# A change to a kernel

A Trainium2 kernel in raw Bass. Each change is traced through the code before it is run; then its result is given, and at the end why.

## The inputs

From the reference program:

~~~python
D_MODEL = 1024
BATCH = 1
SEQ = 512
DEPTH = 1
CHUNK = 64
D_MIX = D_MODEL
ATTN_HEADS = 8
ATTN_KV_HEADS = 2
HEAD_DIM = 64
ATTN_GROUP = ATTN_HEADS // ATTN_KV_HEADS
WINDOW = 128
WIN_CHUNKS = WINDOW // CHUNK
BAND = (WIN_CHUNKS + 1) * CHUNK
D_ATTN = ATTN_HEADS * HEAD_DIM
D_KV = ATTN_KV_HEADS * HEAD_DIM
POOL_WINDOWS = (2, 4, 8, 16)
POOL_GROUPS = len(POOL_WINDOWS)
D_POOL = D_MIX - D_ATTN
POOL_GROUP_DIM = D_POOL // POOL_GROUPS
D_IN = D_ATTN + 2 * D_KV + D_POOL
REL_BUCKETS = 32
REL_MAX_DIST = 128
PEER_KEYS = 128
PEER_EXPERTS = PEER_KEYS * PEER_KEYS
PEER_HEADS = 8
PEER_TOPK = 16
PEER_QDIM = 256
PEER_HALF = PEER_QDIM // 2
PEER_TOKEN_BLOCK = 128
EPS = 1e-6
NEG_INF = -1e30
DEPTH_2 = 2
GRID_W = 64
CTX_LEN = 256
N_MIXERS = 4
NORM_EPS = 1e-6
ROPE_THETA = 10000.0
BLOCK = 128
NEG_INF_2 = -1e30
DIFF_HEADS = D_MODEL // (2 * HEAD_DIM)
DIFF_V_DIM = 2 * HEAD_DIM
DIFF_QK_WIDTH = 2 * DIFF_HEADS * HEAD_DIM
DIFF_V_WIDTH = DIFF_HEADS * DIFF_V_DIM
def setup_inputs(seed=0):
    out = dict(first_inputs(seed))
    for name, value in second_inputs(seed + 1).items():
        if name != "x":
            out[name + "_2"] = value
    return out
def setup_inputs(seed=0):
    import zlib
    import numpy as np
    out = dict(_drawn_inputs(seed))
    spreads = {}
    factors = {'norm1_g': 4.196,
     'q_norm_g': 8.0,
     'k_norm_g': 8.0,
     'attn_sinks': 8.0,
     'pool_scale': 4.859,
     'norm2_g': 49.881,
     'norm2_2': 10.149,
     'diff_q_norm_2': 8.0,
     'diff_k_norm_2': 8.0,
     'diff_lam_q1_2': 64.0,
     'diff_lam_k1_2': 64.0,
     'diff_lam_q2_2': 200.0,
     'diff_lam_k2_2': 8.0,
     'diff_subln_2': 40.296,
     'rel_bias': 3.129,
     'sc_w_in_2': 3.597,
     'sc_conv_w_2': 3.606,
     'sc_w_out_2': 3.606}
    for name, (base, spread) in spreads.items():
        noise = np.random.default_rng([zlib.crc32(name.encode()), seed]).standard_normal(out[name].shape)
        drawn = base * np.exp(spread * noise) if base else spread * noise
        out[name] = jnp.asarray(drawn.astype(out[name].dtype))
    for name, factor in factors.items():
        out[name] = (out[name] * factor).astype(out[name].dtype)
    return out
~~~

## The kernel

This version passes the check below. Parts that the changes do not touch are left out, as marked.

~~~python
from contextlib import ExitStack
import numpy as np
import concourse.bass as bass
from concourse import mybir
F32 = mybir.dt.float32
F32R = mybir.dt.float32r
I32 = mybir.dt.int32
U32 = mybir.dt.uint32
ACT = mybir.ActivationFunctionType
ALU = mybir.AluOpType
AX_X = mybir.AxisListType.X
P = 128
D = 1024
DC = D // P
T = 512
TT = T // P
TC = 256
KEYS = T + TC
KTS = KEYS // P
# ... lines 20 to 23 left out
HEADS = 8
BAND = 256
REL = 384
POOL_WINDOWS = (2, 4, 8, 16)
PEER_HEADS = 8
TOPK = 16
# ... lines 30 to 36 left out
U_WQ = U_WOUT + DC
U_PEER = U_WQ + 2 * PEER_HEADS
GROUP = P // 2
GROUPS = P // GROUP
U_VALUES = U_PEER + P
U_DIFF = U_PEER + 2 * P
U_WO = U_DIFF + 3 * DC
FF_UNITS = 3 * FF_TILES
# ... lines 45 to 48 left out
N_UNITS = U_FF1 + FF_UNITS
RING = 8
# ... lines 51 to 53 left out
SECTIONS = 12
ADA_SLOTS = 4
ADA_FROM = 2
LOW_FROM = 24
# ... lines 58 to 63 left out
BUNCH = 4
SPAN = 8
ROWS = 4
PICKS = 16
# ... lines 68 to 73 stand in the diff
        out[name] = (at, width)
        at += width
    return out, (at + 15) // 16 * 16
PAR, N_PAR = columns([("norm1", 8), ("norm2", 8), ("qg", 1), ("kg", 1), ("pool_scale", 4), ("sinks", 8),
                      ("n1", 16), ("n2", 16), ("dq", 1), ("dk", 1), ("subln", 1), ("ada_b", 96),
                      ("c", 8), ("cc", 8), ("conv", 24), ("lam", 256), ("rel_bias", 8)])
CON, N_CON = columns([("ident", 128), ("blocks", 128), ("ones", 128), ("rot", 128), ("iota", 128),
                      ("one", 1), ("eps", 1), ("epsd", 1), ("inv", 64), ("pair", 4),
# ... lines 82 to 93 stand in the diff
    with ExitStack() as ctx:
        size = (nc.sbuf_bytes_remaining - 128) // 64 * 64
        base = (nc.sbuf_base + 63) // 64 * 64
        ctx.enter_context(nc.sbuf_tensor("arena", [P, size // 4], F32, align_bytes=64))
        def at(name, off, shape, dt=F32):
            assert off + int(np.prod(shape[1:])) * 4 <= size, (name, off, size)
            return nc.alloc_sbuf_tensor_at(name, shape, dt, offset=base + int(off))
# ... lines 101 to 105 left out
        hi = at("unit_hi", 0, [P, RING, D], F32R)
        lo = at("unit_lo", 32 * KB, [P, RING, D], F32R)
        raw = at("unit_raw", 32 * KB, [P, RING, D])
        stage = at("stage", 64 * KB, [P, 2, BUNCH, T])
        X = 80 * KB
        x = at("x", X, [P, DC, T])
        R0 = X + 16 * KB
        hn_hi = at("hn_hi", R0, [P, DC, T], F32R)
        hn_lo = at("hn_lo", R0 + 16 * KB, [P, DC, T], F32R)
        R1 = R0 + 32 * KB
        mix_hi = at("mix_hi", R1, [P, DC, T], F32R)
        mix_lo = at("mix_lo", R1 + 16 * KB, [P, DC, T], F32R)
        R2 = R1 + 32 * KB
        END = (size - 4 * (N_PAR + N_CON + 192 + 128)) // 64 * 64 - 64
        par = at("par", END, [P, N_PAR])
        con = at("con", END + 4 * N_PAR, [P, N_CON])
        modraw = at("modraw", END + 4 * (N_PAR + N_CON), [P, SECTIONS, 16])
        gmod = at("gmod", END + 4 * (N_PAR + N_CON + 192), [P, 128])
        NT = END // 64 * 64 - 12 * KB
        sq = at("sq", NT, [P, 2, T])
        std = at("std", NT + 4 * KB, [P, T])
# ... lines 127 to 131 left out
        bias = at("swa_bias", 64 * KB, [P, HEADS, BAND])
# ... lines 133 to 179 left out
        gp_hi = at("gp_hi", R2, [P, 4, T], F32R)
        gp_lo = at("gp_lo", R2 + 8 * KB, [P, 4, T], F32R)
        gp = at("gp", R2 + 16 * KB, [P, 4, T])
        gel = at("gel", R2 + 16 * KB, [P, 2, T])
# ... lines 184 to 199 stand in the diff
        stats = at("stats", small, [P, 2, 2, 4])
        lamt = at("lamt", small + 128, [P, 72])
        onorm = at("out_norm", small + 512, [P, 3, HEADS, TT])
        Od = [at(f"Od{h}", (R0 + 24 * KB if h < 4 else R2 + 25 * KB) + 2 * KB * h, [P, T]) for h in range(HEADS)]
# ... lines 204 to 206 left out
        ps = ctx.enter_context(nc.psum_tensor("ps", [P, 8, 512], F32))
        def pc(name, a=0, n=None):
            o, w = PAR[name]
            return par[:, o + a:o + a + (w - a if n is None else n)]
# ... lines 211 to 213 left out
        ident, blocks, ones, rot, iota = (cc(n) for n in ("ident", "blocks", "ones", "rot", "iota"))
        eps, epsd = cc("eps"), cc("epsd")
        def mod(layer, section):
            s = 6 * layer + section
            return modraw[:, s, 0:8]
        def gain(k):
            return gmod[:, 8 * k:8 * k + 8]
# ... lines 221 to 232 stand in the diff
            four = ps[:, 0:4, :] if t else ps[:, 4:8, :]
            return four.rearrange("p b n -> p (b n)").rearrange("p (h k) -> p h k", h=HEADS)
# ... lines 235 to 243 left out
        hi_ready, lo_ready, unit_used = sem("hi_ready"), sem("lo_ready"), sem("unit_used")
# ... lines 245 to 254 left out
        x_done = sem("x_done")
        out_stored = sem("out_stored")
        sq_ready = sem("sq_ready")
        sq_added = sem("sq_added")
        mean_ready = sem("mean_ready")
# ... lines 260 to 264 left out
        hn_ready = sem("hn_ready")
# ... lines 266 to 269 left out
        hn_hi_ready = sem("hn_hi_ready")
# ... lines 271 to 287 left out
        y_full = sem("y_full")
# ... lines 289 to 291 left out
        hd_done = sem("hd_done")
        hd_bs = sem("hd_bs")
        hd_n = sem("hd_n")
        hd_ev = sem("hd_ev")
        hd_rot = sem("hd_rot")
        v_done, v_ev = sem("v_done"), sem("v_ev")
# ... lines 298 to 311 left out
        std_ready = sem("std_ready")
        nrm_ready = sem("nrm_ready")
# ... lines 314 to 328 left out
        x_spilled = sem("x_spilled")
        x_back = sem("x_back")
        cs_in = sem("cs_in")
        ctx_in_sem = sem("ctx_in_sem")
        sc_c = sem("sc_c")
        sc_cu = sem("sc_cu")
        mod_ready = sem("mod_ready")
        gains_ready = sem("gains_ready")
# ... lines 337 to 345 left out
        a_stored = [sem("a_stored0"), sem("a_stored1")]
# ... lines 347 to 349 left out
        X_PEER = DC
        X_WO = X_PEER + DC
        X_FF0 = X_WO + DC
        X_SCO = X_FF0 + DC * (FF_TILES // 2)
        X_FF1 = X_SCO + DC
        X_ALL = X_FF1 + DC * (FF_TILES // 2)
# ... lines 356 to 367 stand in the diff
                sp.dma_start(raw[:, s], src).then_inc(landed[s], 16)
            def load_range(a, b):
                n = max(0, (b - a) // RING)
                if n >= 2:
                    with sp.Fori(0, n) as i:
                        for k in range(RING):
                            load_unit(a + k, per=RING, i=i)
                    a += n * RING
                for u in range(a, b):
                    load_unit(u)
            sp.dma_start(par[:, :], params).then_inc(params_in, 16)
            load_unit(0)
            sp.dma_start(con[:, :], consts).then_inc(consts_in, 16)
            for c in range(DC):
                sp.dma_start(x[:, c], x_in[:, c]).then_inc(x_loaded[c], 16)
            for u in range(1, RING):
                load_unit(u)
            sp.dma_start(con2[:, :], consts2).then_inc(con2_in, 16)
            sp.dma_start(poolw[:, :, :], pool_w).then_inc(con2_in, 16)
            load_range(RING, U_WIN + 15)
            sp.wait_ge(rel_stored, 16)
# ... lines 389 to 391 left out
            sp.wait_ge(zero_made, 1)
# ... lines 393 to 397 left out
            def load_ada(m):
                sp.wait_ge(ada_used, m + 1)
                sp.dma_start(araw[m % ADA_SLOTS][:, :], ada_w[m]).then_inc(ada_landed[m % ADA_SLOTS], 16)
            sp.wait_ge(half_ready, 2 * DC)
            sp.wait_ge(sc_ready, 2 * PEER_HEADS)
            sp.sem_inc(ada_used, ADA_SLOTS)
            for m in range(ADA_SLOTS):
# ... lines 405 to 414 stand in the diff
            sp.wait_ge(out_stored, 16 * DC)
        @block.gpsimd
        def _(pool):
            def low_part(u, per=0, i=None):
                pool.wait_ge(hi_ready, u + 1 if i is None else i * per + (u + 1))
                for part in range(4):
                    cols = slice(part * (D // 4), (part + 1) * (D // 4))
# ... lines 422 to 475 left out
        def _(pe):
            mm = nc.tensor.matmul
            def unit_chunk(u, c):
                s, cols = u % RING, slice(c * P, (c + 1) * P)
                return hi[:, s, cols], lo[:, s, cols]
            def mm3(dst, wh, wl, ah, al, start, stop):
                mm(dst, wh, ah, start=start, stop=False)
                mm(dst, wh, al, start=False, stop=False)
                return mm(dst, wl, ah, start=False, stop=stop)
            def unit_in(u, per=0, i=None):
                made, n = lo_ready, u + 1
                if U_PEER + LOW_FROM <= u < U_DIFF + LAG:
                    made, n = value_lo_ready, u + 1 - (U_PEER + LOW_FROM)
                elif u >= U_DIFF + LAG:
                    n -= U_DIFF + LAG - (U_PEER + LOW_FROM)
                pe.wait_ge(made, n if i is None else i * per + n)
            def project(u, dst, ah, al, per=0, i=None, ready=None):
                unit_in(u, per, i)
                for c in range(DC):
                    if ready is not None:
                        pe.wait_ge(ready[0], ready[1] + c + 1)
                    wh, wl = unit_chunk(u, c)
                    last = mm3(dst, wh, wl, ah[:, c], al[:, c], c == 0, c == DC - 1)
                last.then_inc(unit_used, 1)
            def norm(k):
                W = NORMS[k][1]
                pe.wait_ge(sq_added, (DC - 1) * (WHOLE[k] + 1))
                mm(ps[:, SQUARES_BANK[k], :W], ones, std[:, :W], start=True, stop=True).then_inc(mean_ready, 1)
# ... lines 504 to 571 left out
            for n in range(10):
# ... lines 573 to 577 left out
                else:
                    band_scores(0)
                    unit_in(u)
                    for t in range(TT):
                        tok = slice(t * P, (t + 1) * P)
                        for c in range(DC):
                            wh, wl = unit_chunk(u, c)
# ... lines 585 to 645 left out
            pe.wait_ge(cact_ready, 1)
            for u in range(P):
# ... lines 648 to 653 stand in the diff
                if 0 <= m < SECTIONS * DC:
                    ada_step(m)
            def value_unit(v, i=None, first=False, final=False):
# ... lines 657 to 670 stand in the diff
                        last.then_inc(y_full, 1)
                    elif m == DC - 1:
                        last.then_inc(unit_used, 1)
            pe.wait_ge(ada_turned, SECTIONS)
# ... lines 675 to 678 left out
                    value_unit(RING + v, i)
            for v in range(P - RING, P):
# ... lines 681 to 687 stand in the diff
                    pe.wait_ge(hd_done, m - 1)
                last = mm(ps[:, 4 + m % 2, :], blocks, nb[:, m % 2, 0:T], start=True, stop=True)
                if m < DC:
                    last = mm(ps[:, 6 + m % 2, 0:TC], blocks, nb[:, m % 2, T:KEYS], start=True, stop=True)
                last.then_inc(hd_bs, 1)
            def rotate(m):
                pe.wait_ge(hd_n, m + 1)
                src = Kd[:, m, 0:T] if m < DC else Qd[:, m - DC, :]
                mm(ps[:, 4 + m % 2, :], rot, src, start=True, stop=True).then_inc(hd_rot, 1)
            def behind_unit(s):
                squares, turned = behind(s)
                if squares is not None:
# ... lines 700 to 760 stand in the diff
            def at_scores(a):
                h, qt = a // TT, a % TT
                for m in range(2):
                    if a:
                        pe.wait_ge(at_exp, 3 * (a - 1) + m + 1)
                    rows = slice(64 * ((h + m) % 2), 64 * ((h + m) % 2) + 64)
                    for keys in (slice(0, T), slice(T, KEYS)):
                        last = mm(SD[m][:, keys], Qd[rows, 4 * m + h // 2, qt * P:(qt + 1) * P],
                                  Kd[rows, 4 * m + h // 2, keys], start=True, stop=True)
                    last.then_inc(at_s, 1)
            def at_transpose(a):
# ... lines 772 to 774 left out
                for k in range(KTS):
                    cols = slice(k * P, (k + 1) * P)
# ... lines 777 to 795 left out
            def at_spread(h, bank=7):
                pe.wait_ge(at_inv, h // 2 + 1)
                if h and bank == 7:
                    pe.wait_ge(at_on, h)
                for t in range(TT):
# ... lines 801 to 813 stand in the diff
                    at_scores(a + 2)
                at_transpose(a)
# ... lines 816 to 830 left out
            def feed_forward(L, U, x0):
# ... lines 832 to 838 left out
                def down(g, u, i=None):
                    n = f0 + 2 * (g + 1)
                    pe.wait_ge(ff_p, n if i is None else i * 8 + n)
                    for m in range(DC):
                        n = x0 + DC * g + m - 3
                        pe.wait_ge(x_done, n if i is None else i * (4 * DC) + n)
                        for k in range(2):
                            if m == 0:
                                unit_in(u + k, 24, i)
                            wh, wl = unit_chunk(u + k, m)
# ... lines 849 to 875 left out
        def _(act):
            activation = nc.scalar.activation
            def split_hi(u, per=0, i=None):
# ... lines 879 to 882 left out
                else:
                    act.wait_ge(landed[u % RING], i * (16 * per // RING) + 16 * (u // RING + 1))
                activation(hi[:, u % RING], raw[:, u % RING], ACT.Copy).then_inc(hi_ready, 1)
            def used(u, per=0, i=None):
                act.wait_ge(unit_used, u + 1 if i is None else i * per + (u + 1))
            def square(k, c):
# ... lines 889 to 899 stand in the diff
                    for c in range(DC):
                        square(k, c)
                activation(rstd[:, 0:1], eps, ACT.Sqrt)
                act.wait_ge(mean_ready, WHOLE[k] + 1)
                if ahead:
                    split_hi(ahead[0])
                activation(std[:, :W], ps[:, SQUARES_BANK[k], :W], ACT.Sqrt, bias=eps, scale=P / D).then_inc(std_ready, 1)
                for c in range(DC):
                    act.wait_ge(nrm_ready, DC * (WHOLE[k] - 1) + c + 1)
                    if shift is None:
                        activation(dst[:, c], nrm[:, c % 2, :W], ACT.Copy).then_inc(hn_hi_ready, 1)
                    else:
                        activation(dst[:, c], nrm[:, c % 2, :W], ACT.Identity,
                                   bias=shift[:, c:c + 1]).then_inc(hn_hi_ready, 1)
                    if c % 2 == 0 and c // 2 + 1 < len(ahead):
                        split_hi(ahead[c // 2 + 1])
# ... lines 916 to 928 left out
            def seam_high(k, h, c):
# ... lines 930 to 933 left out
                else:
                    activation(hn_hi[:, c, HALVES[h]], seam_nrm(c), ACT.Identity,
                               bias=shift[:, c:c + 1]).then_inc(half_hi, 1)
# ... lines 937 to 1053 left out
            def gelu(u):
                used(U_PEER + u)
                g = u // BUNCH
                if u % BUNCH == 0 and g >= 2:
                    act.wait_ge(a_stored[g % 2], 16 * (g // 2))
                activation(stage[:, g % 2, u % BUNCH], ps[:, u % 4, :], ACT.Gelu).then_inc(gel_done, 1)
                split_hi(U_PEER + u + AHEAD)
                if u % BUNCH == BUNCH - 1:
                    act.wait_ge(gel_done, u + 1)
                    act.dma_start(act_dram[BUNCH * g:BUNCH * (g + 1)].rearrange("u j t -> j u t"),
                                  stage[:, g % 2]).then_inc(a_stored[g % 2], 16)
# ... lines 1065 to 1072 left out
            for u in range(P):
                gelu(u)
                if u in EXP_AT:
# ... lines 1076 to 1086 stand in the diff
                        load_gates(g)
                        load_acts(g)
            def value_hi(v, i=None, gates=None, acts=None):
                act.wait_ge(w_chain, v + 1 if i is None else i * (2 * RING) + (v + 1))
                activation(gp_hi[:, v % 4, 0:DENSE], gp[:, v % 4, 0:DENSE], ACT.Copy).then_inc(p_hi_ready, 1)
                if acts == 2 and i is None:
                    for s in a_stored:
                        act.wait_ge(s, 16 * (P // BUNCH // 2))
                if acts is not None:
                    load_acts(acts, i)
# ... lines 1097 to 1104 stand in the diff
            for v in range(P - RING, P):
                value_hi(v, acts=P // BUNCH - 1 if v == P - RING else None)
# ... lines 1107 to 1121 stand in the diff
                whole = slice(0, P)
                low, high = slice(0, P // 2), slice(P // 2, P)
                moves = [(whole, whole)] if n < DC // 2 else [(low, high), (high, low)]
# ... lines 1125 to 1136 stand in the diff
                last = activation(nb[:, m % 2, 0:T], ps[:, 4 + m % 2, :], ACT.Sqrt, bias=eps, scale=P / HD)
                if m < DC:
                    last = activation(nb[:, m % 2, T:KEYS], ps[:, 6 + m % 2, 0:TC], ACT.Sqrt, bias=eps, scale=P / HD)
                last.then_inc(hd_std, 1)
            def behind_unit(s):
                if behind(s)[0] is not None:
                    head_std(behind(s)[0])
                split_hi(U_DIFF + s + AHEAD)
            for n in range(DC):
# ... lines 1146 to 1173 stand in the diff
                    act.wait_ge(at_m, 3 * a + m + 1)
                    activation(Ed[a % 3][:, m, :], SD[m], ACT.Exp, bias=stats[:, a % 2, m, 0:1],
                               accum_out=stats[:, a % 2, m, 2:3]).then_inc(at_exp, 1)
            def at_second(a):
                act.wait_ge(at_m, 3 * a + 3)
                activation(Ed[a % 3][:, 1, :], Ed[a % 3][:, 1, :], ACT.Copy, scale=stats[:, a % 2, 1, 3:4])\
                    .then_inc(at_exp, 1)
            def at_copy(h):
                act.wait_ge(at_pv, h + 1)
                activation(Od[h][:, :], ps[:, 6, :], ACT.Copy).then_inc(at_o, 1)
            def at_roots(h):
# ... lines 1185 to 1193 stand in the diff
                    at_exps(a + 2)
                if h and qt == 3:
# ... lines 1196 to 1199 left out
                activation(PTd[h % 2][:, :, qt * P:(qt + 1) * P], TD.rearrange("p (k q) -> p k q", q=P),
                           ACT.Copy).then_inc(at_pt, 1)
# ... lines 1202 to 1205 left out
                if a == 2:
                    act.dma_start(x[:, 3:DC], x_dram[:, 3:DC]).then_inc(x_back, 16)
                if a == N_AT - 2:
                    act.dma_start(x[:, 0:3], x_dram[:, 0:3]).then_inc(x_back, 16)
# ... lines 1210 to 1258 left out
        def _(dve):
            V = nc.vector
            chain = [0]
            def link(ins):
                chain[0] += 1
                ins.then_inc(dve_done, 1)
                dve.wait_ge(dve_done, chain[0])
            def square_sum(k, c):
                W = NORMS[k][1]
                dve.wait_ge(sq_ready, DC * WHOLE[k] + c + 1)
                if c > 1:
                    dve.wait_ge(sq_added, (DC - 1) * WHOLE[k] + c - 1)
                V.tensor_tensor(std[:, :W], std[:, :W], sq[:, c % 2, :W], ALU.add).then_inc(sq_added, 1)
# ... lines 1272 to 1486 left out
            key_lows = [LOW_FROM]
            def lows(n):
                for u in range(key_lows[0], min(key_lows[0] + n, P + LAG)):
                    unit_low(U_PEER + u)
                    s, after = (u - ADA_FROM - DC) // DC, (u - ADA_FROM - DC) % DC
                    if after == 5 and 2 <= s < SECTIONS:
                        turn(s)
                key_lows[0] += n
            def select(t, between):
# ... lines 1496 to 1533 left out
                to = gate if t else mine[:, :].rearrange("p (h k) -> p h k", k=TOPK)
                link(V.tensor_tensor(to, gate, gsm[:, 1, :].unsqueeze(2).broadcast_to([P, PEER_HEADS, TOPK]), ALU.mult))
            def join_gates(t, first_low):
                V.tensor_copy(gsum[:, t - 1, 0:TOPK], sel[:, t, 2, 0:TOPK])
                for h in range(1, PEER_HEADS):
# ... lines 1539 to 1545 left out
                    if h >= first_low:
                        lows(1)
# ... lines 1548 to 1553 stand in the diff
            select(2, 0)
            turn(1)
            join_gates(2, 5)
            select(3, 2)
            join_gates(3, 1)
# ... lines 1559 to 1565 stand in the diff
                if n == 0:
                    dve.wait_ge(g_loaded[s % 2], 16 * (s // 2 + 1))
                if k == 0:
                    dve.wait_ge(a_loaded[g % 2], 16 * (g // 2 + 1))
                if v >= 4:
                    dve.wait_ge(unit_used, U_VALUES + v - 3)
# ... lines 1572 to 1574 left out
            def value_lo(v):
                dve.wait_ge(p_hi_ready, v + 1)
                V.tensor_tensor(gp_lo[:, v % 4, 0:DENSE], gp[:, v % 4, 0:DENSE], gp_hi[:, v % 4, 0:DENSE].bitcast(F32),
                                ALU.subtract).then_inc(p_ready, 1)
            def weigh_picks(b):
                cols = slice(PICKS * b, PICKS * (b + 1))
                dve.wait_ge(picks_in[b], 16 * PICKS)
                link(V.tensor_tensor(picked[:, cols], picked[:, cols], mine[:, cols], ALU.mult))
            def add_row(k):
# ... lines 1584 to 1588 left out
                else:
                    dve.wait_ge(row_added, k)
                    last = V.scalar_tensor_tensor(own[:, :], vrows[:, k % ROWS, :], picked[:, k:k + 1], own[:, :],
                                                  ALU.mult, ALU.add)
# ... lines 1593 to 1622 stand in the diff
                link(V.reduce_sum(lamt[:, HD + v:HD + v + 1], lamt[:, 0:HD], AX_X))
            V.tensor_scalar(gain(8)[:, 0:1], pc("dq"), HD ** -0.5, None, ALU.mult)
            V.tensor_scalar(gain(7), pc("subln").broadcast_to([P, DC]), (1.0 - LAM_INIT) * DOWN ** 0.5, None, ALU.mult)\
                .then_inc(lam_s, 1)
            dve.wait_ge(lam_s, 1)
            def head_norm(m):
                W, dst = (KEYS, Kd[:, m]) if m < DC else (T, Qd[:, m - DC])
                dve.wait_ge(hd_std, m + 1)
                link(V.reciprocal(nb[:, m % 2, 0:W], nb[:, m % 2, 0:W]))
                dve.wait_ge(hd_ev, m + 1)
                V.scalar_tensor_tensor(dst, dst, pc("dk") if m < DC else gain(8)[:, 0:1], nb[:, m % 2, 0:W], ALU.mult,
                                       ALU.mult).then_inc(hd_n, 1)
            def rope(m):
                dst = Kd[:, m, 0:T] if m < DC else Qd[:, m - DC, :]
                dve.wait_ge(hd_rot, m + 1)
                if m:
                    dve.wait_ge(hd_done, m)
                V.tensor_tensor(rtmp[:, :], ps[:, 4 + m % 2, :], cs[:, 1], ALU.mult)
                link(V.tensor_tensor(dst, dst, cs[:, 0], ALU.mult))
                V.tensor_tensor(dst, dst, rtmp[:, :], ALU.add).then_inc(hd_done, 1)
            SD = [ps[:, 2 * m:2 * m + 2, :].rearrange("p b n -> p (b n)")[:, 0:KEYS] for m in range(2)]
            def at_max(a, m):
# ... lines 1645 to 1658 stand in the diff
            N_AT = TT * HEADS
            def at_parts(a):
# ... lines 1661 to 1664 left out
            def at_combine(a):
                dve.wait_ge(at_exp, 3 * a + 3)
                V.scalar_tensor_tensor(Ed[a % 3][:, 0, :], Ed[a % 3][:, 0, :], stats[:, a % 2, 0, 3:4],
                                       Ed[a % 3][:, 1, :], ALU.mult, ALU.add).then_inc(at_p, 1)
# ... lines 1669 to 1830 left out
    rows, cols = np.arange(T) // 64, np.arange(T) % 64
# ... lines 1832 to 1842 left out
    xs = nc.dram_tensor("x_dram", (P, DC, T), F32, kind="Internal").ap()
# ... lines 1844 to 1879 left out
    w_units = np.concatenate(parts)
# ... lines 1881 to 1919 left out
~~~

## The check

Each version is built for the chip and then run in the instruction-level simulator with its race detector on. The run must end, and the outputs must be finite and agree with the reference within bounds. A version can fail by a data race, a semaphore race, a deadlock, NaN or inf, wrong values, a read of memory that it has not written, or a refusal by the build. The simulator fills memory that was never written with NaN and refuses most reads of bytes that still belong to an earlier tile.

## Change 1, to the kernel above

~~~diff
--- before.py
+++ after.py
@@ -68,6 +68,9 @@
 LAG = AHEAD - 1
 FIRST_ROW = 11
 LAST_ROW = 125
+CTX_LOAD = 106
+CTX_SQUARE = 109
+FINAL = (6, 7, 0, 1, 2, 3, 4, 5)
 def columns(widths):
     at, out = 0, {}
     for name, width in widths:
@@ -82,12 +85,7 @@
                       ("fold", G), ("token", 1)])
 CON2, N_CON2 = columns([("onehot", REL), ("band", BAND)])
 def behind(s):
-    kind, n = s // DC, s % DC
-    if kind == 0:
-        return (n - 1 if n >= 1 else None), (n - 2 if n >= 2 else None)
-    if kind == 1:
-        return (DC - 1 if n == 0 else None), (DC - 2 + n if n < 2 else None)
-    return (DC + n - 1 if n >= 1 else None), (DC + n - 2 if n >= 2 else None)
+    return (s - 1 if 1 <= s <= 2 * DC else None), (s - 2 if 2 <= s < 2 * DC + 2 else None)
 def build_program(nc, w_units, x_in, ctx_in, params, consts, consts2, trig, pool_w, subkeys, ada_w, out,
                   rel_dram, gate_dram, act_dram, x_dram):
     KB = 1024
@@ -184,16 +182,20 @@
         pf = at("pf", R2 + 20 * KB, [P, 2, T])
         pp_hi = at("pp_hi", R1, [P, 2, 4, T], F32R)
         pp_lo = at("pp_lo", R1 + 16 * KB, [P, 2, 4, T], F32R)
-        cT = at("cT", R2, [P, DC, TC])
-        cn_hi = at("cn_hi", R1, [P, DC, TC], F32R)
-        cn_lo = at("cn_lo", R1 + 8 * KB, [P, DC, TC], F32R)
+        cfirst = at("context_first", R1, [P, DC, TC])
+        csq = at("context_squares", R1 + 8 * KB, [P, DC, TC])
+        crstd = at("context_rstd", R2 + 28 * KB, [P, TC])
+        cnrm = at("context_nrm", R0 + 24 * KB, [P, DC, TC])
+        cT = at("cT", 64 * KB, [P, DC, TC])
+        cn_hi = at("cn_hi", 72 * KB, [P, DC, TC], F32R)
+        cn_lo = at("cn_lo", 64 * KB, [P, DC, TC], F32R)
         Kd = at("Kd", R2, [P, DC, KEYS])
         Vd = [at(f"Vd{h}", (R1 + 16 * KB if h < 5 else R2 + 9 * KB) + 3 * KB * h, [P, KTS, P]) for h in range(HEADS)]
         Qd = at("Qd", R1, [P, DC, T])
         cs = at("cs", X, [P, 2, T])
         nb = at("nb", X + 4 * KB, [P, 2, KEYS])
         rtmp = at("rtmp", X + 10 * KB, [P, T])
-        Ed = [at(f"Ed{k}", off, [P, 2, KEYS]) for k, off in enumerate((R0, R0 + 6 * KB, X))]
+        Ed = [at(f"Ed{k}", off, [P, 2, KEYS]) for k, off in enumerate((X, R0, R0 + 6 * KB))]
         PTd = [at(f"PTd{h}", off, [P, KTS, T]) for h, off in enumerate((R0 + 12 * KB, 68 * KB))]
         ob = at("ob", 64 * KB, [P, T])
         small = R1 + 31 * KB
@@ -221,12 +223,12 @@
         NORMS = [(x, T, pc("norm1"), None, hn_hi, hn_lo),
                  (x, T, pc("norm2"), None, hn_hi, hn_lo),
                  (x, T, gain(0), mod(0, 0), hn_hi, hn_lo),
-                 (cT, TC, gain(1), gain(6), cn_hi, cn_lo),
+                 None,
                  (x, T, gain(2), mod(0, 3), hn_hi, hn_lo),
                  (x, T, gain(3), mod(1, 0), hn_hi, hn_lo),
                  (x, T, gain(4), mod(1, 3), hn_hi, hn_lo)]
         SQUARES_BANK = (7, 7, 7, 7, 7, 0, 7)
-        WHOLE = {0: 0, 2: 1, 3: 2, 5: 3}
+        WHOLE = {0: 0, 3: 1, 2: 2, 5: 3}
         SEAM = {1: 0, 4: 1, 6: 2}
         HALVES = (slice(0, T // 2), slice(T // 2, T))
         def band_bank(t):
@@ -356,12 +358,12 @@
         block = ctx.enter_context(nc.Block())
         @block.sync
         def _(sp):
-            def load_unit(u, per=0, i=None):
+            def load_unit(u, per=0, i=None, of=None):
                 s = u % RING
                 if i is None:
                     if u >= RING:
                         sp.wait_ge(unit_used, u - RING + 1)
-                    src = w_units[u]
+                    src = w_units[u if of is None else of]
                 else:
                     sp.wait_ge(unit_used, i * per + (u - RING + 1))
                     src = w_units[bass.ds(i * per + u, 1)].rearrange("a p n -> (a p) n")
@@ -405,10 +407,18 @@
                 load_ada(m)
             for u in range(P):
                 load_unit(U_PEER + RING + u)
+                if u == CTX_LOAD:
+                    sp.wait_ge(mod_ready, SECTIONS)
+                    sp.dma_start(cfirst[:, :, :], ctx_in).then_inc(ctx_in_sem, 16)
                 m = u - ADA_FROM + ADA_SLOTS
                 if ADA_SLOTS <= m < SECTIONS * DC:
                     load_ada(m)
-            load_range(U_PEER + RING + P, N_UNITS)
+            sp.wait_ge(a_stored[0], 16 * (P // BUNCH // 2))
+            sp.dma_start(cT[:, :, :], ctx_in).then_inc(ctx_in_sem, 16)
+            load_range(U_PEER + RING + P, U_DIFF + DC)
+            for n in range(2 * DC):
+                load_unit(U_DIFF + DC + n, of=U_DIFF + DC + (n + DC) % (2 * DC))
+            load_range(U_DIFF + 3 * DC, N_UNITS)
             for c in range(DC):
                 sp.wait_ge(x_done, X_ALL - DC + c + 1)
                 sp.dma_start(out[:, c], x[:, c]).then_inc(out_stored, 16)
@@ -648,6 +658,9 @@
                 if u >= 4:
                     pe.wait_ge(gel_done, u - 3)
                 project(U_PEER + u, ps[:, u % 4, :], hn_hi, hn_lo)
+                if u == CTX_SQUARE + DC + 2:
+                    pe.wait_ge(sq_added, (DC - 1) * (WHOLE[3] + 1))
+                    mm(ps[:, 4, 0:TC], ones, csq[:, 0, :], start=True, stop=True).then_inc(mean_ready, 1)
                 m = u - ADA_FROM
                 if m == 0:
                     pe.wait_ge(tk_done, 2 * PEER_HEADS)
@@ -657,14 +670,14 @@
                 u = U_VALUES + v
                 unit_in(u, RING, i)
                 pe.wait_ge(p_ready, v + 1 if i is None else i * RING + (v + 1))
-                for m in range(DC):
+                for n, m in enumerate(FINAL if final else range(DC)):
                     if first and m == DC // 2:
                         pe.wait_ge(gel_done, P)
                     wh, wl = unit_chunk(u, m)
                     last = mm3(ps[:, (4 + m) % DC, G:T], wh, wl, gp_hi[:, v % 4, 0:DENSE], gp_lo[:, v % 4, 0:DENSE], first,
                                final)
                     if final:
-                        if m == 0:
+                        if n == 0:
                             pe.wait_ge(row_added, G)
                         last = mm(ps[:, (4 + m) % DC, 0:G], own[:, m * P:(m + 1) * P], cc("fold"), start=True,
                                   stop=True)
@@ -681,7 +694,6 @@
                 value_unit(v, final=v == P - 1)
             pe.wait_ge(y_full, DC)
             pe.sem_inc(unit_used, 1)
-            norm(2)
             def head_squares(m):
                 pe.wait_ge(hd_sq, m + 1)
                 if m >= 2:
@@ -700,61 +712,49 @@
                     head_squares(squares)
                 if turned is not None:
                     rotate(turned)
-            def keys_own(n):
+            def context_bank(n):
+                return ps[:, 2 + n // 2 % 2, TC * (n % 2):TC * (n % 2 + 1)]
+            def keys_context(n):
                 unit_in(U_DIFF + n)
                 for c in range(DC):
-                    if n == 0:
-                        pe.wait_ge(hn_ready, DC * WHOLE[2] + c + 1)
                     wh, wl = unit_chunk(U_DIFF + n, c)
-                    mm3(ps[:, n % 2, :], wh, wl, hn_hi[:, c], hn_lo[:, c], c == 0, c == DC - 1)
-            def keys_context(n):
-                for c in range(DC):
-                    if n == 0:
-                        pe.wait_ge(hn_ready, DC * WHOLE[3] + c + 1)
+                    mm3(context_bank(n), wh, wl, cn_hi[:, c], cn_lo[:, c], c == 0, c == DC - 1)
+            pe.wait_ge(hn_ready, DC * (WHOLE[3] + 1))
+            pe.wait_ge(x_done, X_WO - DC + 2)
+            for n in range(4):
+                keys_context(n)
+                if n == 1:
+                    norm(2)
+            for c in range(DC):
+                pe.wait_ge(hn_ready, DC * WHOLE[2] + c + 1)
+                for n in range(2):
                     wh, wl = unit_chunk(U_DIFF + n, c)
-                    last = mm3(ps[:, 2 + n % 2, 0:TC], wh, wl, cn_hi[:, c], cn_lo[:, c], c == 0, c == DC - 1)
-                last.then_inc(unit_used, 1)
-            for n in range(2):
-                keys_own(n)
-                if n == 0:
-                    norm(3)
+                    last = mm3(ps[:, n, :], wh, wl, hn_hi[:, c], hn_lo[:, c], c == 0, c == DC - 1)
+                    if c == DC - 1:
+                        last.then_inc(unit_used, 1)
             for n in range(DC):
                 if n >= 2:
                     pe.wait_ge(hd_ev, n - 1)
-                    keys_own(n)
-                keys_context(n)
+                    project(U_DIFF + n, ps[:, n % 2, :], hn_hi, hn_lo)
+                    if n + 2 < DC:
+                        keys_context(n + 2)
                 behind_unit(n)
-            for n in range(0, DC, 2):
-                u = U_DIFF + DC + n
-                unit_in(u + 1)
-                both = slice(u % RING, u % RING + 2)
-                for t in range(KTS):
-                    j = KTS * (n // 2) + t
-                    if j < 4:
-                        pe.wait_ge(hd_ev, DC)
-                    else:
-                        pe.wait_ge(v_ev, j - 3)
-                    (a_hi, a_lo, tok) = (hn_hi, hn_lo, t * P) if t < TT else (cn_hi, cn_lo, (t - TT) * P)
-                    dst = ps[:, j % 4, 0:2 * P].rearrange("p (h v) -> p h v", h=2)
-                    for c in range(DC):
-                        cols = slice(c * P, (c + 1) * P)
-                        last = mm3(dst, a_hi[:, c, tok:tok + P], a_lo[:, c, tok:tok + P], hi[:, both, cols],
-                                   lo[:, both, cols], c == 0, c == DC - 1)
-                    last.then_inc(v_done, 1)
-                    if t == 0:
-                        behind_unit(DC + n)
-                pe.wait_ge(v_done, KTS * (n // 2 + 1))
-                pe.sem_inc(unit_used, 2)
-                behind_unit(DC + n + 1)
             for n in range(DC):
-                if n < 2:
-                    pe.wait_ge(v_ev, KTS * DC // 2)
-                else:
-                    pe.wait_ge(hd_ev, DC + n - 1)
-                project(U_DIFF + 2 * DC + n, ps[:, n % 2, :], hn_hi, hn_lo)
-                behind_unit(2 * DC + n)
-            head_squares(2 * DC - 1)
-            rotate(2 * DC - 2)
+                pe.wait_ge(hd_ev, DC + n - 1)
+                project(U_DIFF + DC + n, ps[:, n % 2, :], hn_hi, hn_lo)
+                behind_unit(DC + n)
+            def values_of(n, t):
+                j = KTS * (n // 2) + t
+                if j >= 2:
+                    pe.wait_ge(v_ev, j - 1)
+                both = slice((U_DIFF + 2 * DC + n) % RING, (U_DIFF + 2 * DC + n) % RING + 2)
+                (a_hi, a_lo, tok) = (hn_hi, hn_lo, t * P) if t < TT else (cn_hi, cn_lo, (t - TT) * P)
+                dst = ps[:, 6 + j % 2, 0:2 * P].rearrange("p (h v) -> p h v", h=2)
+                for c in range(DC):
+                    cols = slice(c * P, (c + 1) * P)
+                    last = mm3(dst, a_hi[:, c, tok:tok + P], a_lo[:, c, tok:tok + P], hi[:, both, cols],
+                               lo[:, both, cols], c == 0, c == DC - 1)
+                last.then_inc(v_done, 1)
             SD = [ps[:, 2 * m:2 * m + 2, :].rearrange("p b n -> p (b n)") for m in range(2)]
             TD = ps[:, 4:6, :].rearrange("p b n -> p (b n)")
             N_AT = TT * HEADS
@@ -801,13 +801,21 @@
                     last = mm(ps[:, bank, t * P:(t + 1) * P], onorm[:, 2, h, t:t + 1].broadcast_to([P, P]), ident,
                               start=True, stop=True)
                 last.then_inc(at_back, 1)
-            pe.wait_ge(hd_ev, 2 * DC)
-            pe.wait_ge(hd_done, DC + DC // 2 + 1)
-            at_scores(0)
-            rotate(2 * DC - 1)
-            pe.wait_ge(hd_done, 2 * DC)
+            for n in range(0, DC, 2):
+                unit_in(U_DIFF + 2 * DC + n + 1)
+                if n == DC - 2:
+                    pe.wait_ge(hd_done, 2 * DC)
+                    at_scores(0)
+                for t in range(KTS):
+                    if n == DC - 2 and t == KTS - 1:
+                        at_scores(1)
+                    values_of(n, t)
+                    if t == 1:
+                        behind_unit(2 * DC + n)
+                pe.wait_ge(v_done, KTS * (n // 2 + 1))
+                pe.sem_inc(unit_used, 2)
+                behind_unit(2 * DC + n + 1)
             pe.wait_ge(v_ev, KTS * DC // 2)
-            at_scores(1)
             for a in range(N_AT):
                 h, qt = a // TT, a % TT
                 if a + 2 < N_AT:
@@ -889,11 +897,12 @@
                 src, W = NORMS[k][0:2]
                 if k == 0:
                     act.wait_ge(hn_hi_ready, c + 1)
-                elif k != 3:
+                else:
                     act.wait_ge(x_done, {2: X_WO, 5: X_SCO}[k] - DC + c + 1)
                 if c >= 3:
                     act.wait_ge(sq_added, (DC - 1) * WHOLE[k] + c - 2)
-                activation(std[:, :W] if c == 0 else sq[:, c % 2, :W], src[:, c], ACT.Square).then_inc(sq_ready, 1)
+                activation(std[:, :W] if c == 0 else sq[:, c % 2, :W], src[:, FINAL[c] if k == 2 else c], ACT.Square)\
+                    .then_inc(sq_ready, 1)
             def norm(k, squares=False, ahead=()):
                 _, W, _, shift, dst, _ = NORMS[k]
                 if squares:
@@ -1076,11 +1085,18 @@
                     n = EXP_AT.index(u)
                     act.wait_ge(gx_ready, n + 1)
                     activation(sel[:, ORDER[n], 2, :], sel[:, ORDER[n], 2, :], ACT.Exp).then_inc(gx_done, 1)
+                if 0 <= u - CTX_SQUARE < DC:
+                    act.wait_ge(ctx_in_sem, 16)
+                    activation(csq[:, u - CTX_SQUARE, :], cfirst[:, u - CTX_SQUARE], ACT.Square).then_inc(sq_ready, 1)
+                if u == CTX_SQUARE + DC + 3:
+                    act.wait_ge(mean_ready, WHOLE[3] + 1)
+                    activation(crstd[:, :], ps[:, 4, 0:TC], ACT.Sqrt, bias=eps, scale=P / D).then_inc(std_ready, 1)
                 if u == LOADS_AT:
                     act.wait_ge(mine_at, 2)
                     for s in scattered:
                         act.wait_ge(s, 16 * SLOTS)
                     act.wait_ge(ada_used, ADA_SLOTS + SECTIONS * DC)
+                    act.wait_ge(mean_ready, WHOLE[3] + 1)
                     for s in a_stored:
                         act.wait_ge(s, 16)
                     for g in range(2):
@@ -1097,8 +1113,14 @@
                 if gates is not None:
                     load_gates(gates, i)
                 split_hi(U_VALUES + v + AHEAD, 2 * RING, i)
+            def context_high(c):
+                act.wait_ge(nrm_ready, DC * (WHOLE[3] - 1) + c + 1)
+                activation(cn_hi[:, c], cnrm[:, c], ACT.Identity, bias=gain(6)[:, c:c + 1]).then_inc(hn_hi_ready, 1)
             for v in range(RING):
                 value_hi(v, acts=2 if v == BUNCH else None)
+                if v >= BUNCH:
+                    for c in range(2 * (v - BUNCH), 2 * (v - BUNCH) + 2):
+                        context_high(c)
             with act.Fori(0, P // (2 * RING) - 1) as i:
                 for v in range(2 * RING):
                     value_hi(RING + v, i, gates={0: 2, SPAN: 3}.get(v), acts=3 + v // BUNCH if v % BUNCH == 0 else None)
@@ -1107,15 +1129,13 @@
             for c in range(DC):
                 square(2, c)
             act.wait_ge(x_done, X_WO)
-            act.dma_start(cT[:, :, :], ctx_in).then_inc(ctx_in_sem, 16)
-            act.wait_ge(gains_ready, 1)
+            act.dma_start(x_dram, x[:, :, :]).then_inc(x_spilled, 16)
             norm(2)
-            act.dma_start(x_dram, x[:, :, :]).then_inc(x_spilled, 16)
-            act.wait_ge(ctx_in_sem, 16)
-            norm(3, squares=True)
-            act.wait_ge(hn_ready, DC * WHOLE[3])
+            act.wait_ge(hn_ready, DC * (WHOLE[2] + 1))
             act.wait_ge(x_spilled, 16)
             act.dma_start(cs[:, :, :], trig).then_inc(cs_in, 16)
+            def context_bank(n):
+                return ps[:, 2 + n // 2 % 2, TC * (n % 2):TC * (n % 2 + 1)]
             def head_evict(m, n):
                 if m >= 2:
                     act.wait_ge(hd_n, m - 1)
@@ -1125,12 +1145,12 @@
                 for to, of in moves:
                     last = activation(nb[to, m % 2, 0:T], ps[of, n % 2, :], ACT.Square)
                     if m < DC:
-                        last = activation(nb[to, m % 2, T:KEYS], ps[of, 2 + n % 2, 0:TC], ACT.Square)
+                        last = activation(nb[to, m % 2, T:KEYS], context_bank(n)[of], ACT.Square)
                 last.then_inc(hd_sq, 1)
                 for to, of in moves:
                     last = activation(Kd[to, m, 0:T] if m < DC else Qd[to, m - DC, :], ps[of, n % 2, :], ACT.Copy)
                     if m < DC:
-                        last = activation(Kd[to, m, T:KEYS], ps[of, 2 + n % 2, 0:TC], ACT.Copy)
+                        last = activation(Kd[to, m, T:KEYS], context_bank(n)[of], ACT.Copy)
                 last.then_inc(hd_ev, 1)
             def head_std(m):
                 act.wait_ge(hd_bs, m + 1)
@@ -1146,28 +1166,20 @@
                 used(U_DIFF + n)
                 head_evict(n, n)
                 behind_unit(n)
-            for n in range(0, DC, 2):
-                for t in range(KTS):
-                    j = KTS * (n // 2) + t
-                    act.wait_ge(v_done, j + 1)
-                    activation(Vd[n][:, t, :], ps[:, j % 4, 0:P], ACT.Copy)
-                    activation(Vd[n + 1][:, t, :], ps[:, j % 4, P:2 * P], ACT.Copy).then_inc(v_ev, 1)
-                    if t == 0:
-                        behind_unit(DC + n)
-                behind_unit(DC + n + 1)
             for n in range(DC):
-                used(U_DIFF + 2 * DC + n)
+                used(U_DIFF + DC + n)
                 head_evict(DC + n, n)
-                behind_unit(2 * DC + n)
-            head_std(2 * DC - 1)
+                behind_unit(DC + n)
             act.wait_ge(lam_s, 1)
             activation(lamt[:, 66:68], lamt[:, 64:66], ACT.Exp).then_inc(lam_e, 1)
             N_AT = TT * HEADS
             SD = [ps[:, 2 * m:2 * m + 2, :].rearrange("p b n -> p (b n)")[:, 0:KEYS] for m in range(2)]
             TD = ps[:, 4:6, :].rearrange("p b n -> p (b n)")[:, 0:KEYS]
             def at_exps(a):
-                if a == 2:
+                if a == 0:
                     act.wait_ge(hd_done, 2 * DC)
+                if a == 1:
+                    act.wait_ge(v_done, KTS * DC // 2)
                 if a >= 3:
                     act.wait_ge(at_t, a - 2)
                 for m in range(2):
@@ -1185,9 +1197,21 @@
                 act.wait_ge(at_mc, h + 2)
                 activation(onorm[:, 1, h:h + 2, :], onorm[:, 0, h:h + 2, :], ACT.Sqrt, bias=epsd, scale=DOWN)\
                     .then_inc(at_std, 1)
-            for a in range(2):
-                at_exps(a)
-                at_second(a)
+            for n in range(0, DC, 2):
+                for t in range(KTS):
+                    j = KTS * (n // 2) + t
+                    act.wait_ge(v_done, j + 1)
+                    activation(Vd[n][:, t, :], ps[:, 6 + j % 2, 0:P], ACT.Copy)
+                    activation(Vd[n + 1][:, t, :], ps[:, 6 + j % 2, P:2 * P], ACT.Copy).then_inc(v_ev, 1)
+                    if t == 1:
+                        behind_unit(2 * DC + n)
+                    if n == DC - 2 and t == 1:
+                        at_exps(0)
+                    if n == DC - 2 and t == 3:
+                        at_second(0)
+                behind_unit(2 * DC + n + 1)
+            at_exps(1)
+            at_second(1)
             for a in range(N_AT):
                 h, qt = a // TT, a % TT
                 if a + 2 < N_AT:
@@ -1548,6 +1572,24 @@
                 link(V.tensor_scalar(sel[:, t, 0, :], expert[:, :], float(DENSE), cc("token"), ALU.mult, ALU.add))
                 link(V.tensor_scalar(gidx[:, t - 1, :], sel[:, t, 0, :], float((t - 1) * P), None, ALU.add))
                 V.sem_inc(gates_made, 1)
+            def gains():
+                dve.wait_ge(mod_ready, SECTIONS)
+                for k, (name, layer, section, v) in enumerate([("n1", 0, 1, 0), ("n1", 0, 1, 1), ("n2", 0, 4, 0),
+                                                               ("n1", 1, 1, 0), ("n2", 1, 4, 0)]):
+                    V.scalar_tensor_tensor(gain(k), modraw[:, 6 * layer + section, DC * v:DC * (v + 1)], 1.0,
+                                           pc(name, DC * layer, DC), ALU.add, ALU.mult)
+                link(V.tensor_copy(gain(6), modraw[:, 0, DC:2 * DC]))
+                V.sem_inc(gains_ready, 1)
+            def context_beside(u):
+                c = u - CTX_SQUARE - LAG - 1
+                if 1 <= c < DC:
+                    dve.wait_ge(sq_ready, DC * WHOLE[3] + c + 1)
+                    if c > 1:
+                        dve.wait_ge(sq_added, (DC - 1) * WHOLE[3] + c - 1)
+                    V.tensor_tensor(csq[:, 0, :], csq[:, 0, :], csq[:, c, :], ALU.add).then_inc(sq_added, 1)
+                if c == DC + 4:
+                    dve.wait_ge(std_ready, WHOLE[3] + 1)
+                    link(V.reciprocal(crstd[:, :], crstd[:, :]))
             select(1, 0)
             turn(0)
             join_gates(1, PEER_HEADS)
@@ -1559,7 +1601,11 @@
             select(0, 2)
             V.tensor_scalar(row_at[:, :], expert[:, :], float(U_VALUES * P), None, ALU.add).then_inc(mine_at, 1)
             V.tensor_scalar(act_at[:, :], expert[:, :], float(T), cc("token"), ALU.mult, ALU.add).then_inc(mine_at, 1)
-            lows(P + LAG - key_lows[0])
+            lows(CTX_LOAD - key_lows[0])
+            gains()
+            for u in range(CTX_LOAD, P + LAG):
+                lows(1)
+                context_beside(u)
             def weigh(v):
                 g, k = v // BUNCH, v % BUNCH
                 s, n = v // SPAN, v % SPAN
@@ -1593,30 +1639,37 @@
                 last.then_inc(row_added, 1)
             ROW_STEPS = [FIRST_ROW + (k if k < PICKS else PICKS + (k - PICKS) * (LAST_ROW - FIRST_ROW - PICKS) // (G - PICKS))
                          for k in range(G)]
+            def context_scale(c):
+                dve.wait_ge(ctx_in_sem, 32)
+                dve.wait_ge(unit_used, U_VALUES)
+                V.scalar_tensor_tensor(cnrm[:, c], cT[:, c], gain(1)[:, c:c + 1], crstd[:, :], ALU.mult, ALU.mult)\
+                    .then_inc(nrm_ready, 1)
+            def context_low(c):
+                dve.wait_ge(hn_hi_ready, DC * WHOLE[3] + c + 1)
+                V.scalar_tensor_tensor(cn_lo[:, c], cnrm[:, c], gain(6)[:, c:c + 1], cn_hi[:, c].bitcast(F32), ALU.add,
+                                       ALU.subtract).then_inc(hn_ready, 1)
             weigh(0)
             for v in range(P):
                 if v + 1 < P:
                     weigh(v + 1)
                 value_lo(v)
                 unit_low(U_VALUES + v + LAG)
+                if 2 <= v < 6:
+                    for c in range(2 * (v - 2), 2 * (v - 2) + 2):
+                        context_scale(c)
+                if 6 <= v < 10:
+                    for c in range(2 * (v - 6), 2 * (v - 6) + 2):
+                        context_low(c)
                 for k in range(G):
                     if ROW_STEPS[k] == v:
                         add_row(k)
-            for m in range(DC):
-                dve.wait_ge(y_full, m + 1)
+            for n, m in enumerate(FINAL):
+                dve.wait_ge(y_full, n + 1)
                 V.tensor_tensor(x[:, m], ps[:, (4 + m) % DC, :], x[:, m], ALU.add).then_inc(x_done, 1)
-                if m > 1:
-                    square_sum(2, m - 1)
+                if n > 1:
+                    square_sum(2, n - 1)
             square_sum(2, DC - 1)
-            dve.wait_ge(mod_ready, SECTIONS)
-            for k, (name, layer, section, v) in enumerate([("n1", 0, 1, 0), ("n1", 0, 1, 1), ("n2", 0, 4, 0),
-                                                           ("n1", 1, 1, 0), ("n2", 1, 4, 0)]):
-                V.scalar_tensor_tensor(gain(k), modraw[:, 6 * layer + section, DC * v:DC * (v + 1)], 1.0,
-                                       pc(name, DC * layer, DC), ALU.add, ALU.mult)
-            V.tensor_copy(gain(6), modraw[:, 0, DC:2 * DC]).then_inc(gains_ready, 1)
-            dve.wait_ge(gains_ready, 1)
             norm(2)
-            norm(3, sums=True)
             dve.wait_ge(x_spilled, 16)
             for v in range(2):
                 link(V.tensor_tensor(lamt[:, 0:HD], pc("lam", 2 * v * HD, HD), pc("lam", (2 * v + 1) * HD, HD), ALU.mult))
@@ -1645,14 +1698,13 @@
                 dve.wait_ge(at_s, 2 * a + m + 1)
                 V.reduce_max(stats[:, a % 2, m, 0:1], SD[m], AX_X, negate=True).then_inc(at_m, 1)
             dve.wait_ge(cs_in, 16)
-            for m in range(2 * DC + 1):
-                if m < 2 * DC:
-                    head_norm(m)
-                else:
-                    for k in range(2):
-                        at_max(0, k)
+            for m in range(2 * DC):
+                head_norm(m)
                 if m:
                     rope(m - 1)
+            rope(2 * DC - 1)
+            for k in range(2):
+                at_max(0, k)
             dve.wait_ge(lam_e, 1)
             link(V.tensor_tensor(lamt[:, 68:69], lamt[:, 67:68], lamt[:, 66:67], ALU.subtract))
             link(V.tensor_scalar(lamt[:, 69:70], lamt[:, 68:69], -LAM_INIT, None, ALU.add))
~~~

### Trace

1. The diff, hunk by hunk.
- Constants CTX_LOAD 106, CTX_SQUARE 109 and `FINAL`. `behind(s)` becomes linear.
- Buffers: `cfirst`/`csq` at R1, `crstd` at R2+28 KB, `cnrm` over the upper half of `hn_lo`, `cT`/`cn_lo` at 64 KB, `cn_hi` at 72 KB. `Ed` slots rotate.
- `NORMS[3]` is None; `WHOLE` puts the context second.
- SP: two context loads, and Q units loaded before V.
- PE: context mean in bank 4; final order `FINAL`; context keys in banks 2 and 3, two per bank; order K, Q, V; scores 0 and 1 inside V.
- ACT: context squares, root and high parts, new evictions.
- DVE: `gains`, `context_beside`, `context_scale`, `context_low`, final order, rope order.

2. `ctx_in_sem`: ACT waits 16 at u=109..116, and SP's second load raises it to 32. That load follows `a_stored[0]` at 16*16=256, which needs the store of group 30, issued by ACT at u=123. Every wait for 16 is over by then. DVE waits 32. This closes.

3. Does `cT` hit `stage`? `stage` half 0 is 64..72 KB, and the 256 covers its last store. `cn_hi` at 72 KB is half 1. ACT waits both `a_stored` in `value_hi(4, acts=2)` before `context_high(0)`. `cn_lo[c]` covers `cT[c]`, but scales run at v=2..5, lows at v=6..9, and each low waits `hn_hi_ready` 8+c+1, which follows the scale. Closed.

4. Counts. Context squares bring `sq_ready` from 8 to 16 and `sq_added` from 7 to 14; PE waits 7*2=14. `mean_ready` and `std_ready` reach 2. `nrm_ready` reaches 8, and norm(2) waits 8+c+1. `hn_ready` reaches 16, then 24 after norm(2). These agree.

5. Can the key phase lock? The PE mean at u=119 needs squares through ACT u=116. DVE adds c=7 at its u=117+LAG, whose high part ACT makes at u=116. ACT takes the root at u=120; DVE reads it at 122+LAG, below P+LAG. SP at 106 waits `mod_ready` 12; turn(11) falls at low 103, inside `lows(CTX_LOAD - ...)`. The value of LOADS_AT is left out; nothing printed puts it before 117.

6. Value phase: ACT v=4 needs weigh(4), issued in DVE v=3, and scales 0,1 from DVE v=2. At v=7 it needs scales 6,7 from v=5. DVE v=9 needs highs 6,7 from ACT v=7. No cycle. `cnrm` waits `unit_used` at U_VALUES, so the key projections have left `hn_lo`.

7. Final: `FINAL` begins 6,7, using banks (4+6)%8=2 and 3. PE waits `x_done` 16-8+2=10, which is exactly those two additions, before context keys enter banks 2 and 3. Own keys in banks 0 and 1 wait `hn_ready`, after all additions. norm(2) in bank 7 waits `sq_added` 21. Closed.

8. Loads: positions DC+n read DC+(n+8)%16, so Q lands at 8..15 and V at 16..23. Projections and `both` match. V banks 6 and 7 were last read by head_std(7), before evictions PE has waited for.

9. `Ed[0]` at X covers `cs`; `at_exps(0)` waits `hd_done` 16. `Ed[1]` covers `hn_hi`; `at_exps(1)` waits `v_done` 24. The reload of x[0:3] at a=30 now meets slot 30%3=0; ACT has just evicted TD for a=30, though the wait before that copy is left out. That copy can be right only after the transposes of a=30. No fault is printed.

10. Late locks: values_of(6,3), j=21, waits `v_ev` 20, given by ACT t=1 before `at_exps(0)`. PE issued `at_scores(0)` before the pair. `at_scores(1)` waits `at_exp` 2, given there. head_std(15) sits at ACT t=1, matching PE's behind_unit(16) after t=1. No cycle.

11. Context banks: `ps[:, 2 + n // 2 % 2, TC * (n % 2):...]`. Keys 0,1 fill bank 2, keys 2,3 bank 3, keys 4,5 bank 2 again, keys 6,7 bank 3. PE at n=2 waits `hd_ev` 1, so only eviction 0 is complete. It projects into bank 0, then `keys_context(4)` writes bank 2 columns 0:256. Eviction 1 reads bank 2 columns 256:512.

12. Does something else order eviction 1 before `keys_context(4)`? PE's behind_unit(1) runs head_squares(0), needing `hd_sq` 1 only. head_squares(1) comes in behind_unit(2), after the write. `unit_in(U_DIFF+4)` needs the high part ACT makes in behind_unit(4-AHEAD) or, if AHEAD is above 4, already in the value phase. AHEAD is left out. But keys_context(3) must run before PE raises `unit_used` for U_DIFF, and ACT's behind_unit(0) follows that. So unit 3 must be split in the value phase, whose last split is U_DIFF-1+AHEAD, and progress needs AHEAD at least 4. Then unit 4 is split no later than behind_unit(0), before eviction 1. No chain is printed.

13. The pattern repeats at n=4: `hd_ev` 3, `keys_context(6)` writes bank 3 while eviction 3 may read its other half. At n=3 and n=5 the waits cover it. The old banks 2+n%2 were separate. The Trainium skill's page on PSUM says two engines collide on the same bank and quadrant even at disjoint columns. Likely timing keeps them apart: project(2) is 24 matmuls of 512 columns, against one split and four activations. Bytes never overlap, so a report depends on the detector ordering whole banks.

14. Weighing: counts, ring order and overlays close. The riskiest access is `keys_context(4)` in bank 2 beside eviction 1, ordered only by `hd_ev` 1 where 2 would cover it. The forecast is a bank conflict reported as a race, with a real chance that a byte-wise or time-wise check lets it through.

Verdict before the run: it fails with a data race (chance of passing: 46 in 100).

### Result

The version failed with a data race.

~~~text
PsumBankConflict: PSUM bank conflict (core 0): PE WRITE(ps) and the earlier Activation READ(ps) both use PSUM bank 2, partitions 0-31, and nothing orders them: the earlier instruction is Activation instruction #818 and engine PE is only synchronized with Activation instructions through #813.
Prior Instruction I-16844 : ACT Activation out=[dt.float32@Kd_136_set+1280:[[6144, 128], [1, 256]]] in=[dt.float32@ps_set+1280:[[4096, 128], [1, 256]], 0, 1, 0] func=ActivationFunctionType.Copy  update:S[hd_ev]++1
Current Instruction I-9517 :  PE Matmult wait:S[lo_ready]>=59 out=[dt.float32@ps_set+1024:[[4096, 128], [1, 256]]] in=[dt.float32r@cn_hi_134_set:[[2048, 128], [1, 256]], dt.float32r@unit_hi_49_set+6144:[[8192, 128], [1, 128]]] start_tensor_calc=True stop_tensor_calc=False tile_size=(128, 128) tile_position=(0, 0) 
~~~

## Trying a fix

Steps 11 to 13 already found this. Activation #818 is eviction 1's copy of `ps+1280` into `Kd+1280`; PE's `ps+1024` write is `keys_context(4)`. Before the first `keys_context` of a bank, PE needs `hd_ev` n: 2 at n=2, 4 at n=4.

~~~diff
--- before.py
+++ after.py
@@ -738,4 +738,5 @@
                     project(U_DIFF + n, ps[:, n % 2, :], hn_hi, hn_lo)
                     if n + 2 < DC:
+                        pe.wait_ge(hd_ev, n - n % 2)
                         keys_context(n + 2)
                 behind_unit(n)
~~~

At n=2 and n=4 both evictions of the bank now finish before PE writes it again; at n=3 and n=5 the wait repeats an older one. Eviction n-1 needs `unit_used` from `project` n-1, and for n=4 `hd_n` 2, which PE's earlier `behind_unit` calls feed, so no cycle forms. No count changes. What remains is a hidden fault in the later value and score phase, which the stopped run never reached. Chance of passing: 81 in 100.

The patched version passed the check.

The run confirms that the added wait clears the reported conflict, in the simulator and not on a chip. It cures the fault and gives up the overlap of eviction n-1, and of the ACT work just before it, with `keys_context(n + 2)` at n=2 and n=4; n=4 had no report of its own. "the first `keys_context` of a bank" should mean its first reuse. "`unit_used` from `project` n-1" is false at n=2: the loop over `c` gives it.

## Why change 1 failed

The deciding rule is exclusion by bank and quadrant, not by bytes. It comes from the Trainium skill's PSUM page, which says that two engines in one bank and quadrant at once raise `PSUM_COLLISION`, and that colliding readers mostly get wrong data. Before the change `ps[:, 2 + n % 2, 0:TC]` held one key per bank, so `hd_ev` n-1 covered eviction n-2, the bank's last reader. Whether the accesses overlap on a chip was not run.

The trace in hindsight. The forecast before the first run was right, at close odds. Steps 11 and 12 decided it: neither the `hd_ev` wait, `head_squares(0)` nor the unit handshake gives the missing order. Steps 5, 9 and 12 rested partly on left-out lines: LOADS_AT, the wait before the TD copy, and AHEAD. The result settles the doubt of steps 13 and 14: disjoint bytes do not excuse the pair. The same gap at n=4, which step 13 names, is closed in the patched version by the wait for `hd_ev` 4.

To carry over. When a change packs two results into one PSUM bank and the same quadrants, check that every write there is ordered against another engine's reads of either result. A wait sized for one result per bank can leave its neighbour's reader unordered, and disjoint columns do not excuse that.
